# A change to a kernel

A Trainium2 kernel in raw Bass. Each change is traced through the code before it is run; then its result is given, and at the end why.

## The inputs

From the reference program:

~~~python
D_MODEL = 1024
BATCH = 1
SEQ = 512
DEPTH = 2
GROUP_WIDTH = 256
MIX_WIDTH = 4 * GROUP_WIDTH
NORM_EPS = 1e-6
SSM_HEADS = 4
SSM_HEAD_DIM = 64
SSM_GROUPS = 2
SSM_STATE = 64
SSM_CONV = 4
SSM_CHUNK = 128
SSM_XBC = SSM_HEADS * SSM_HEAD_DIM + 2 * SSM_GROUPS * SSM_STATE
SSM_IN = GROUP_WIDTH + SSM_XBC + SSM_HEADS
LRU_BLOCKS = 4
LRU_BLOCK_DIM = 64
LRU_CONV = 4
LRU_C = 8.0
LRU_IN = 2 * GROUP_WIDTH
RWKV_HEADS = 4
RWKV_HEAD_DIM = 64
RWKV_DECAY_LORA = 64
RWKV_ICLR_LORA = 64
RWKV_GATE_LORA = 128
RWKV_GN_EPS = 64e-5
RWKV_IN = 3 * GROUP_WIDTH + RWKV_DECAY_LORA + RWKV_ICLR_LORA + RWKV_GATE_LORA
NSA_HEADS = 4
NSA_HEAD_DIM = 64
NSA_CMP_STRIDE = 16
NSA_CMP_LEN = 2 * NSA_CMP_STRIDE
NSA_CMP_HIDDEN = 256
NSA_SEL_BLOCK = 64
NSA_SEL_TOPN = 16
NSA_WINDOW = 512
NSA_Q_BLOCK = 128
NSA_FORCE = 1e4
NSA_IN = NSA_HEADS * NSA_HEAD_DIM + 6 * NSA_HEAD_DIM + 3 * NSA_HEADS
N_IN = SSM_IN + LRU_IN + RWKV_IN + NSA_IN
PEER_HEADS = 8
PEER_NKEYS = 128
PEER_KEY_DIM = 128
~~~

The reference program's inputs, by name, type and shape:

~~~text
x: float32 [1, 512, 1024]
mix_norm: float32 [2, 1024]
w_in: float32 [2, 1024, 2960]
w_out: float32 [2, 1024, 1024]
ssm_conv_w: float32 [2, 4, 512]
ssm_conv_b: float32 [2, 512]
ssm_dt_bias: float32 [2, 4]
ssm_a_log: float32 [2, 4]
ssm_d: float32 [2, 4]
ssm_norm: float32 [2, 256]
lru_conv_w: float32 [2, 4, 256]
lru_conv_b: float32 [2, 256]
lru_wa: float32 [2, 4, 64, 64]
lru_ba: float32 [2, 4, 64]
lru_wi: float32 [2, 4, 64, 64]
lru_bi: float32 [2, 4, 64]
lru_lambda: float32 [2, 256]
rwkv_mu: float32 [2, 1024]
rwkv_w0: float32 [2, 256]
rwkv_w2: float32 [2, 64, 256]
rwkv_a0: float32 [2, 256]
rwkv_a2: float32 [2, 64, 256]
rwkv_g2: float32 [2, 128, 256]
rwkv_kk: float32 [2, 256]
rwkv_ka: float32 [2, 256]
rwkv_rk: float32 [2, 4, 64]
rwkv_ln_w: float32 [2, 256]
rwkv_ln_b: float32 [2, 256]
nsa_cmp_pos: float32 [2, 2, 32, 64]
nsa_cmp_w1: float32 [2, 2, 2048, 256]
nsa_cmp_w2: float32 [2, 2, 256, 64]
ffn_norm: float32 [2, 1024]
peer_wq: float32 [2, 1024, 2048]
peer_keys: float32 [2, 8, 2, 128, 128]
peer_u: float32 [2, 16384, 1024]
peer_v: float32 [2, 16384, 1024]
final_norm: float32 [1024]
~~~

## The kernel

This version passes the check below. Parts that the changes do not touch are left out, as marked.

~~~python
import math
from contextlib import ExitStack, contextmanager
import numpy as np
import concourse.bass as bass
from concourse import mybir
F32 = mybir.dt.float32
F32R = mybir.dt.float32r
U32 = mybir.dt.uint32
ALU = mybir.AluOpType
ACT = mybir.ActivationFunctionType
AX = mybir.AxisListType
P = 128
SEQ = 512
# ... lines 14 to 22 left out
T_Q, T_CMP, T_KSKW, T_VSVW = 19, 21, 22, 23
# ... lines 24 to 28 left out
    at = 0
# ... lines 30 to 40 left out
def stage(nc, *names):
    with ExitStack() as held:
        sems = {n: held.enter_context(nc.semaphore(n)) for n in names}
        with nc.Block() as block:
            yield block, sems
        engines = (nc.sync, nc.scalar, nc.vector, nc.tensor, nc.gpsimd)
        for n, s in enumerate(sems.values()):
            engines[n % len(engines)].sem_clear(s)
        nc.all_engine_barrier()
def in_order(engine, done):
    count = [0]
    def step(instruction):
        count[0] += 1
        instruction.then_inc(done, 1)
        engine.wait_ge(done, count[0])
    return step
def make_constants(nc, k, x):
    with stage(nc, "const_done", "x_in") as (block, s):
# ... lines 59 to 63 left out
        def _(pool):
            step = in_order(pool, s["const_done"])
            step(nc.gpsimd.memset(k.ones[:, :], 1.0))
            def keep(out, src, pattern, base, mult, op=ALU.is_ge, fill=0.0):
                step(nc.gpsimd.affine_select(out=out, in_=src, compare_op=op, fill=fill, base=base,
# ... lines 69 to 86 left out
def norm_and_transpose(nc, k, gain, hi, lo, weights, layer_tile, beside, late=None):
    ON_DVE = (2, 4, 6)
    with stage(nc, "weights_in", "beside_in", "zeroed", "squares", "dve_squares", "variance", "deviation", "inverse", "scaled", "turned",
               "hi_done", "late_act", "late_dve", "lo_done") as (block, s):
        @block.sync
        def _(sp):
            for dst, src in beside:
                sp.dma_start(dst, src).then_inc(s["beside_in"], 16)
# ... lines 95 to 98 left out
        if late is None:
            @block.gpsimd
            def _(pool):
                nc.gpsimd.memset(k.cols[:, :, 0:LEAD], 0.0).then_inc(s["zeroed"], 1)
# ... lines 103 to 119 left out
        def _(dve):
# ... lines 121 to 132 left out
            for b in range(DB):
# ... lines 134 to 136 left out
                nc.vector.scalar_tensor_tensor(out=lo[:, b, :], in0=k.bank[b][:, :], scalar=k.vec[:, gain + b:gain + b + 1],
                                               in1=hi[:, b, :].bitcast(F32), op0=ALU.mult, op1=ALU.subtract).then_inc(s["lo_done"], 1)
# ... lines 139 to 149 left out
def three_products(nc, out, left, right, first, last):
    nc.tensor.matmul(out, left[0], right[0], start=first, stop=False)
    nc.tensor.matmul(out, left[0], right[1], start=False, stop=False)
    return nc.tensor.matmul(out, left[1], right[0], start=False, stop=last)
def project(nc, k, weights, layer_tile, n_tiles, out, lead, x_hi, x_lo, beside=None):
    per = SLOTS
    trips = n_tiles // per
    with ExitStack() as held:
        w_hi = held.enter_context(nc.sbuf_tensor(f"w_hi{n_tiles}", [P, 2, DM], F32R))
        w_lo = held.enter_context(nc.sbuf_tensor(f"w_lo{n_tiles}", [P, 2, DM], F32R))
        with stage(nc, "tile_done", "act_out", "dve_out", "hi_done", "lo_done", *[f"weights_in{u}" for u in range(per)],
# ... lines 161 to 171 left out
            def _(sp):
                for u in range(per):
                    sp.sem_inc(loaded[u], 16)
# ... lines 175 to 180 left out
            def _(pe):
                def trip(it, last_trip):
                    for u in range(per):
                        pe.wait_ge(s["lo_done"], it * per + (u + 1))
                        pe.wait_ge(s["dve_out"] if u % 2 else s["act_out"], it * (per // 2) + (u // 2 + 1))
                        for b in range(DB):
                            c = slice(b * P, (b + 1) * P)
# ... lines 188 to 200 left out
            def place(it, u):
                at = it * per + u
                at = slice(at, at + 1) if isinstance(it, int) else bass.ds(at, 1)
                return out[:, at, lead:lead + SEQ].rearrange("p a t -> p (a t)")
            @block.scalar
            def _(act):
                def hi(it, u):
                    act.wait_ge(loaded[u % per], it * 16 + 16 * (u // per + 1))
                    nc.scalar.copy(w_hi[:, u % 2, :], k.ring[:, u % per, :]).then_inc(s["hi_done"], 1)
                act.sem_inc(s["act_out"], per // 2)
                hi(0, 0)
                hi(0, 1)
                def trip(it, last_trip):
                    for u in range(per):
# ... lines 215 to 217 left out
                        if u % 2 == 0:
                            nc.scalar.copy(place(it, u), k.bank[u][:, :]).then_inc(s["act_out"], 1)
# ... lines 220 to 223 left out
            def _(dve):
                def low(it, u):
                    dve.wait_ge(s["hi_done"], it * per + (u + 1))
                    nc.vector.tensor_tensor(w_lo[:, u % 2, :], k.ring[:, u % per, :], w_hi[:, u % 2, :].bitcast(F32),
                                            ALU.subtract).then_inc(s["lo_done"], 1)
                dve.sem_inc(s["dve_out"], per // 2)
# ... lines 230 to 241 left out
def lay_out(a):
    L = DEPTH
# ... lines 244 to 260 left out
    rows = lambda v: np.broadcast_to(v[:, None, :], (L, P, v.shape[1]))
    vecs = np.concatenate([
# ... lines 263 to 268 left out
        rows(a["ssm_dt_bias"]), rows(a["ssm_a_log"]),
# ... lines 270 to 288 left out
def conv(nc, k, step, out, tile, weight, bias):
    src = k.cols[:, tile, :]
    step(nc.vector.tensor_scalar(out, src[:, LEAD - 3:LEAD - 3 + SEQ], k.vec[:, weight:weight + 1],
                                 k.vec[:, bias:bias + 1], ALU.mult, ALU.add))
    for tap in range(1, 4):
        step(nc.vector.scalar_tensor_tensor(out=out, in0=src[:, LEAD - 3 + tap:LEAD - 3 + tap + SEQ],
# ... lines 295 to 307 left out
def ssd_mixer(nc, k, xbc, sz):
    H = SSD_HEADS
    with ExitStack() as held:
        def sb(name, shape):
            return held.enter_context(nc.sbuf_tensor(name, shape, F32))
        c_pad = sb("ssd_c_pad", [P, 2, SEQ])
        decay = k.wide[:, 2:4, :].rearrange("p a c -> p (a c)").rearrange("p (t h l) -> p t h l", t=TT, h=H)
        row_decay = k.xT[:, 0:4, :].rearrange("p t (h l) -> p t h l", h=H)
        scores = k.xT[:, 4:8, :].rearrange("p t (h l) -> p t h l", h=H)
# ... lines 317 to 326 left out
        with stage(nc, "dve_done",
                   "sums", "cs_out", "diffs", "exps", "row_exps", "turned", "xdt_ready", "c_ready", "gram",
# ... lines 329 to 331 left out
            def _(act):
# ... lines 333 to 337 left out
                nc.scalar.activation(to_end[:, :], to_end[:, :], ACT.Exp).then_inc(s["exps"], 1)
                act.wait_ge(s["diffs"], 2)
                nc.scalar.activation(decay, decay, ACT.Exp).then_inc(s["exps"], 1)
                for g in range(2):
                    act.wait_ge(s["gated"], g + 1)
                    nc.scalar.activation(k.xT[:, g, :], y[:, g, :], ACT.Square).then_inc(s["squared"], 1)
# ... lines 344 to 346 left out
            def _(dve):
                step = in_order(dve, s["dve_done"])
# ... lines 349 to 354 left out
                for t in range(TT):
                    dve.wait_ge(s["row_exps"], t + 1)
                    last = nc.vector.tensor_tensor(v4(to_end)[:, t, :],
                                                   k.bank[t][:, :].rearrange("p (h l) -> p h l", h=H)[:, :, P - 1],
                                                   v4(cs)[:, t, :], ALU.subtract)
                last.then_inc(s["diffs"], 1)
                for t in range(TT):
                    for h in range(H):
                        last = nc.vector.tensor_scalar(decay[:, t, h, :], k.bank[t][:, h * P:(h + 1) * P],
                                                       cs[:, t * H + h:t * H + h + 1], 0.0, ALU.subtract, ALU.min)
# ... lines 365 to 381 left out
                dve.wait_ge(s["exps"], 1)
# ... lines 383 to 386 left out
                dve.wait_ge(s["exps"], 2)
# ... lines 388 to 423 left out
            def _(pe):
                nc.tensor.matmul(k.bank[4][:, 0:TT * H], k.upper[:, :], da[:, :], start=True, stop=True).then_inc(s["sums"], 1)
# ... lines 426 to 459 left out
                for g in range(2):
                    pe.wait_ge(s["squared"], g + 1)
                    for t in range(TT):
                        last = nc.tensor.matmul(k.bank[0][:, g * TT + t:g * TT + t + 1], k.xT[:, g, t * P:(t + 1) * P], k.ones[:, 0:1],
# ... lines 464 to 472 left out
class MixersBeside:
# ... lines 474 to 479 left out
    def __init__(self, nc, k, held, xbc, silu_z):
        def sb(name, shape):
            return held.enter_context(nc.sbuf_tensor(name, shape, F32))
# ... lines 483 to 485 left out
        self.nc, self.k, self.step = nc, k, None
        self.xr, self.rate, self.gate_i, self.a = (k.wide[:, n, :].rearrange("p (i t) -> p i t", t=SEQ) for n in range(4))
        self.th, self.den, self.gel, self.scan = (k.xT[:, 2 * n:2 * n + 2, :] for n in range(4))
# ... lines 489 to 507 left out
    def scalar(self, act, s, tile):
# ... lines 509 to 512 left out
        if tile in (12, 13):
            i = tile - 12
            act.wait_ge(s["gates_sum"], i + 1)
            for n, (dst, b) in enumerate(((self.rate, "lru_ba"), (self.gate_i, "lru_bi"))):
# ... lines 517 to 539 left out
    def vector(self, dve, s, tile):
# ... lines 541 to 543 left out
        step, x_pad, xr, gate_i, den = self.step, self.x_pad, self.xr, self.gate_i, self.den
# ... lines 545 to 552 left out
        if tile == 7:
            for i in range(2):
                step(nc.vector.tensor_copy(x_pad[0:64, i, 0, :], xr[0:64, i, :]))
                step(nc.vector.tensor_copy(x_pad[64:128, i, 1, :], xr[64:128, i, :]))
                dve.sem_inc(s["x_ready"], 1)
        if tile in self.CONV_AFTER:
# ... lines 559 to 562 left out
            dve.sem_inc(s["conv_done"], 1)
# ... lines 564 to 612 left out
            step(nc.vector.tensor_tensor(k.mixed[:, 2:4, :], self.scan, self.gel, ALU.mult))
DECAY = math.exp(-0.5)
CH = 32
NCH = SEQ // CH
def rwkv_prepare(nc, k, r):
    pair = lambda ap: ap.rearrange("p i t -> p (i t)")
    mix = r.mix
    slot = lambda i: k.cols[:, i:i + 2, LEAD:LEAD + SEQ]
    vec = lambda name, i: k.vec[:, VEC[name] + i:VEC[name] + i + 1]
    shifted = k.cols[:, T_R:T_R + 8, LEAD - 1:LEAD - 1 + SEQ]
    now = k.cols[:, T_R:T_R + 8, LEAD:LEAD + SEQ]
    diff = k.cols[:, 0:8, LEAD:LEAD + SEQ]
    sig_w, a, bonus, g = k.xT[:, 6:8, :], k.xT[:, 2:4, :], k.xT[:, 0:2, :], k.xT[:, 4:6, :]
# ... lines 626 to 637 stand in the diff
            nc.scalar.activation(r.lpad[0:64, 0, :], mix[0:64, 6, :], ACT.Tanh).then_inc(s["lora_in"], 1)
            nc.scalar.activation(mix[:, 7, :], mix[:, 7, :], ACT.Sigmoid).then_inc(s["lora_in"], 1)
            for i in range(2):
                act.wait_ge(s["lora_out"], 3 * i + 1)
                nc.scalar.activation(sig_w[:, i, :], k.bank[i][:, :], ACT.Sigmoid, bias=vec("w0", i)).then_inc(s["gates"], 1)
                act.wait_ge(s["lora_out"], 3 * i + 2)
                nc.scalar.activation(a[:, i, :], k.bank[2 + i][:, :], ACT.Sigmoid, bias=vec("a0", i)).then_inc(s["gates"], 1)
            act.wait_ge(s["mixed_in"], 1)
            for i in range(2):
                nc.scalar.activation(kk[:, i, :], mix[:, 2 + i, :], ACT.Copy, scale=vec("kk", i)).then_inc(s["kk_ready"], 1)
            act.wait_ge(s["kk_ready"], 2)
            nc.scalar.activation(tmp, kk, ACT.Square).then_inc(s["kk_sq"], 1)
            act.wait_ge(s["lora_out"], 6)
            for i in range(2):
                nc.scalar.copy(g[:, i, :], k.bank[4 + i][:, :]).then_inc(s["gates"], 1)
            act.wait_ge(s["scanned"], 1)
            nc.scalar.activation(pdec, total, ACT.Exp, scale=-DECAY).then_inc(s["exps"], 1)
            nc.scalar.activation(inv, total, ACT.Exp, scale=DECAY).then_inc(s["exps"], 1)
# ... lines 656 to 668 stand in the diff
            def mixed(i):
                step(nc.vector.scalar_tensor_tensor(out=mix[:, i, :], in0=diff[:, i, :], scalar=vec("mu", i),
                                                    in1=now[:, i, :], op0=ALU.mult, op1=ALU.add))
            def low_rank_inputs():
                mixed(6)
                mixed(7)
                dve.wait_ge(s["zeroed"], 1)
                nc.vector.tensor_copy(r.lpad[64:128, 1, :], mix[64:128, 6, :]).then_inc(s["padded"], 1)
                dve.wait_ge(s["padded"], 1)
            for tiles in (slice(6, 8), slice(0, 6)):
                step(nc.vector.tensor_tensor(diff[:, tiles, :], shifted[:, tiles, :], now[:, tiles, :], ALU.subtract))
                if tiles.start == 6:
                    low_rank_inputs()
            for i in (2, 3, 0, 1, 4, 5):
                mixed(i)
                if i == 3:
                    dve.sem_inc(s["mixed_in"], 1)
            dve.wait_ge(s["kk_sum"], 1)
            nc.vector.tensor_scalar(k.dt[:, :], k.bank[6][:, 0:4 * TT], 1e-30, None, ALU.max).then_inc(s["kk_var"], 1)
# ... lines 688 to 691 left out
            nc.vector.tensor_tensor(prev, total, sig_w, ALU.subtract).then_inc(s["scanned"], 1)
            step(nc.vector.tensor_scalar(k.stat[:, 16:18], k.vec[:, VEC["ka"]:VEC["ka"] + 2], -1.0, 1.0, ALU.mult, ALU.add))
            for i in range(2):
                step(nc.vector.tensor_scalar(bonus[:, i, :], a[:, i, :], vec("ka", i), k.stat[:, 16 + i:17 + i], ALU.mult, ALU.add))
            dve.wait_ge(s["kk_dev"], 1)
            step(nc.vector.tensor_scalar(k.dt[:, :], k.dt[:, :], 1e-12, None, ALU.max))
            nc.vector.reciprocal(k.dt[:, :], k.dt[:, :]).then_inc(s["kk_inv"], 1)
            step(nc.vector.tensor_tensor(mix[:, 2:4, :], mix[:, 2:4, :], bonus, ALU.mult))
            for i in range(2):
                dve.wait_ge(s["kk_wide"], i + 1)
                step(nc.vector.tensor_tensor(kk[:, i, :], kk[:, i, :], k.bank[6 + i][:, :], ALU.mult))
            for i in range(2):
                nc.vector.scalar_tensor_tensor(out=tmp[:, i, :], in0=mix[:, i, :], scalar=vec("rk", i),
                                               in1=mix[:, 2 + i, :], op0=ALU.mult, op1=ALU.mult).then_inc(s["rk_ready"], 1)
# ... lines 706 to 717 stand in the diff
                dve.wait_ge(s["rk_sum"], i + 1)
                step(nc.vector.tensor_tensor(bonus[:, i, :], k.bank[i][:, :], mix[:, 4 + i, :], ALU.mult))
        @block.tensor
        def _(pe):
            pe.wait_ge(s["lora_in"], 2)
            for i in range(2):
                for n, rhs in ((0, r.lpad[:, 0, :]), (1, r.lpad[:, 1, :]), (2, mix[:, 7, :])):
                    w = k.lora[:, (n // 2) * 256 + i * P:(n // 2) * 256 + (i + 1) * P]
                    nc.tensor.matmul(k.bank[2 * n + i][:, :], w, rhs, start=True, stop=True).then_inc(s["lora_out"], 1)
            pe.wait_ge(s["kk_sq"], 1)
            for i in range(2):
                for t in range(TT):
# ... lines 730 to 733 left out
            pe.wait_ge(s["kk_inv"], 1)
            for i in range(2):
# ... lines 736 to 740 left out
                last.then_inc(s["kk_wide"], 1)
            pe.wait_ge(s["rk_ready"], 2)
            for i in range(2):
                nc.tensor.matmul(k.bank[i][:, :], k.same[64][:, :], tmp[:, i, :], start=True, stop=True).then_inc(s["rk_sum"], 1)
def rwkv_chunks(nc, k, r):
    N, NT, A16, A32, B, C, D, N2, N2T, INT, IN2 = m = [r.m[:, i, :, :] for i in range(11)]
    IN4, XT, T, Q, W, T2, Q2, Q3 = m[8], m[0], m[7], m[1], m[9], m[10], m[8], m[7]
    of_pair = lambda i: slice(2 * i, 2 * i + 2)
    mid = lambda i: (k.bank[3 * i], k.bank[3 * i + 1], k.bank[3 * i + 2], k.bank[6 + i])
    two = lambda bank, at: bank[:, at:at + 256].rearrange("p (h t) -> p h t", h=2)
    bc = lambda mask: mask.unsqueeze(1).to_broadcast([P, 2, P])
    ident2 = bc(k.ident[:, :])
    PE_STEPS = ("gram", "n2", "n4", "tq", "bv", "w", "tq2", "w2", "q3", "ut", "ta", "local")
    DVE_STEPS = ("n", "int", "n2", "a_d", "in4", "b_c", "t", "tq2", "q3", "rg", "h")
    ACT_STEPS = ("turn", "n2t", "xt", "q", "bv", "w", "w2", "u", "y")
# ... lines 756 to 762 stand in the diff
        act_did = lambda e, i, name, t: after(e, s[f"act_kept{i}"], ACT_STEPS, name, t)
        pool_did = lambda e, i, name, t: after(e, s[f"pool_kept{i}"], POOL_STEPS, name, t)
        pairs = range(2)
        @block.tensor
        def _(pe):
            mm = nc.tensor.matmul
            def turn(i, t):
                c = slice(t * P, (t + 1) * P)
# ... lines 771 to 776 stand in the diff
            for i in pairs:
# ... lines 778 to 791 stand in the diff
                    act_did(pe, i, "turn", t)
                    for h, o, q in of_heads(i):
                        mm(X[:, o], NT[:, h, :], N[:, h, :], start=True, stop=True)
                        last = mm(V[:, o], N[:, h, :], NT[:, h, :], start=True, stop=True)
                    last.then_inc(s[f"product{i}"], 1)
                for i in pairs:
                    X, Y, Z, V = mid(i)
                    dve_did(pe, i, "n2", t)
                    act_did(pe, i, "n2t", t)
                    for h, o, q in of_heads(i):
                        mm(X[:, o], N2T[:, h, :], N2[:, h, :], start=True, stop=True)
                        last = mm(V[:, o], IN2[:, h, :], INT[:, h, :], start=True, stop=True)
                    last.then_inc(s[f"product{i}"], 1)
                for i in pairs:
                    X, Y, Z, V = mid(i)
                    dve_did(pe, i, "in4", t)
                    act_did(pe, i, "xt", t)
                    for h, o, q in of_heads(i):
                        mm(Y[:, o], XT[:, h, :], IN4[:, h, :], start=True, stop=True)
                        last = mm(X[:, o], IN4[:, h, :], XT[:, h, :], start=True, stop=True)
                    last.then_inc(s[f"product{i}"], 1)
                for i in pairs:
                    X, Y, Z, V = mid(i)
                    dve_did(pe, i, "b_c", t)
                    for h, o, q in of_heads(i):
                        last = mm(V[:, q], B[:, h, :], r.vT[:, h, :], start=True, stop=True)
                    last.then_inc(s[f"product{i}"], 1)
                for i in pairs:
                    X, Y, Z, V = mid(i)
                    dve_did(pe, i, "t", t)
                    for h, o, q in of_heads(i):
                        last = mm(Z[:, o], A16[:, h, :], T[:, h, :], start=True, stop=True)
                    last.then_inc(s[f"product{i}"], 1)
                for i in pairs:
                    X, Y, Z, V = mid(i)
                    act_did(pe, i, "w", t)
                    for h, o, q in of_heads(i):
                        mm(Y[:, o], Q[:, h, :], W[:, h, :], start=True, stop=True)
                        last = mm(X[:, o], W[:, h, :], Q[:, h, :], start=True, stop=True)
                    last.then_inc(s[f"product{i}"], 1)
                for i in pairs:
                    X, Y, Z, V = mid(i)
                    dve_did(pe, i, "tq2", t)
                    for h, o, q in of_heads(i):
                        last = mm(Z[:, o], A32[:, h, :], T2[:, h, :], start=True, stop=True)
                    last.then_inc(s[f"product{i}"], 1)
                for i in pairs:
                    X, Y, Z, V = mid(i)
                    act_did(pe, i, "w2", t)
                    for h, o, q in of_heads(i):
                        last = mm(V[:, o], W[:, h, :], Q2[:, h, :], start=True, stop=True)
                    last.then_inc(s[f"product{i}"], 1)
                for i in pairs:
                    X, Y, Z, V = mid(i)
                    dve_did(pe, i, "q3", t)
                    act_did(pe, i, "bv", t)
                    for h, o, q in of_heads(i):
                        last = mm(Z[:, o], Q3[:, h, :], r.bva[:, h, :], start=True, stop=True)
                    last.then_inc(s[f"product{i}"], 1)
                    if t < TT - 1:
                        turn(i, t + 1)
                for i in pairs:
                    X, Y, Z, V = mid(i)
                    act_did(pe, i, "u", t)
                    pool_did(pe, i, "beta_v", t)
                    for h, o, q in of_heads(i):
                        mm(Y[q, 0:P], r.taT[:, h, :], D[:, h, :], start=True, stop=True)
                        mm(Y[q, P:3 * P], r.taT[:, h, :], r.beta_c[:, h, :, :].rearrange("p c d -> p (c d)"), start=True, stop=True)
                        mm(Z[q, 0:P], r.vT[:, h, :], C[:, h, :], start=True, stop=False)
                        last = mm(Z[q, 0:P], r.uT[:, h, :], D[:, h, :], start=False, stop=True)
                    last.then_inc(s[f"product{i}"], 1)
                for i in pairs:
                    X, Y, Z, V = mid(i)
                    pool_did(pe, i, "u", t)
                    for h, o, q in of_heads(i):
                        mm(X[q, 0:256], r.kapT[:, h, :], r.v_c[:, h, :, :].rearrange("p c d -> p (c d)"), start=True, stop=False)
                        last = mm(X[q, 0:256], r.betT[:, h, :], r.u_c[:, h, :, :].rearrange("p c d -> p (c d)"), start=False, stop=True)
                    last.then_inc(s[f"product{i}"], 1)
        @block.vector
        def _(dve):
            step = in_order(dve, s["dve_done"])
# ... lines 873 to 875 left out
            step(nc.vector.tensor_tensor(mk[:, 2, :], k.same[16][:, :], k.same[8][:, :], ALU.subtract))
            step(nc.vector.tensor_tensor(mk[:, 2, :], mk[:, 2, :], k.strict[:, :], ALU.mult))
            step(nc.vector.tensor_tensor(mk[:, 3, :], k.same[32][:, :], k.same[16][:, :], ALU.subtract))
# ... lines 879 to 881 left out
            tt = nc.vector.tensor_tensor
            for t in range(TT):
                c = slice(t * P, (t + 1) * P)
                for i in pairs:
                    X, Y, Z, V = mid(i)
                    hh = of_pair(i)
                    pe_did(dve, i, "gram", t)
                    step(tt(N[:, hh, :], two(X, 0), bc(mk[:, 0, :]), ALU.mult))
                    tt(NT[:, hh, :], two(Y, 0), bc(mk[:, 1, :]), ALU.mult).then_inc(s[f"dve_kept{i}"], 1)
                    dve_did(dve, i, "n", t)
                    tt(INT[:, hh, :], NT[:, hh, :], ident2, ALU.add).then_inc(s[f"dve_kept{i}"], 1)
                for i in pairs:
                    X, Y, Z, V = mid(i)
# ... lines 895 to 897 left out
                    tt(IN2[:, hh, :], two(X, 0), ident2, ALU.add).then_inc(s[f"dve_kept{i}"], 1)
                    tt(A16[:, hh, :], two(Y, 0), bc(mk[:, 2, :]), ALU.mult)
                    tt(A32[:, hh, :], two(Y, 0), bc(mk[:, 3, :]), ALU.mult)
                    tt(D[:, hh, :], two(Y, 256), bc(mk[:, 5, :]), ALU.mult).then_inc(s[f"dve_kept{i}"], 1)
                for i in pairs:
                    X, Y, Z, V = mid(i)
                    hh = of_pair(i)
                    pe_did(dve, i, "n4", t)
                    tt(IN4[:, hh, :], two(X, 0), ident2, ALU.add).then_inc(s[f"dve_kept{i}"], 1)
                    tt(B[:, hh, :], two(Z, 0), bc(mk[:, 4, :]), ALU.mult)
                    tt(C[:, hh, :], two(Z, 256), bc(mk[:, 5, :]), ALU.mult).then_inc(s[f"dve_kept{i}"], 1)
                for i in pairs:
                    X, Y, Z, V = mid(i)
                    pe_did(dve, i, "tq", t)
                    nc.vector.tensor_copy(T[:, of_pair(i), :], two(Y, 0)).then_inc(s[f"dve_kept{i}"], 1)
                for i in pairs:
                    X, Y, Z, V = mid(i)
                    hh = of_pair(i)
                    act_did(dve, i, "q", t)
                    pe_did(dve, i, "tq2", t)
                    step(tt(T2[:, hh, :], T[:, hh, :], two(Y, 0), ALU.subtract))
                    tt(Q2[:, hh, :], Q[:, hh, :], two(X, 0), ALU.subtract).then_inc(s[f"dve_kept{i}"], 1)
                for i in pairs:
                    X, Y, Z, V = mid(i)
                    hh = of_pair(i)
                    pe_did(dve, i, "q3", t)
                    dve_did(dve, i, "tq2", t)
                    tt(Q3[:, hh, :], Q2[:, hh, :], two(V, 0), ALU.subtract).then_inc(s[f"dve_kept{i}"], 1)
                if t == 0:
                    dve.wait_ge(s["zeroed"], 1)
# ... lines 928 to 934 stand in the diff
                        last = tt(r.G(i, t)[q, :, q], k.ident[q, q].unsqueeze(1).to_broadcast([64, 4, 64]), gp[q, :, :], ALU.subtract)
                    last.then_inc(s[f"dve_kept{i}"], 1)
                for i in pairs:
                    X, Y, Z, V = mid(i)
                    pe_did(dve, i, "local", t)
                    hp = X[:, 0:256].rearrange("p (c v) -> p c v", c=4)
                    for e in range(2):
                        q = slice(64 * e, 64 * e + 64)
                        last = tt(r.H(i, t)[q, :, q], hp[q, :, :], r.p_end[q, i, 4 * t:4 * t + 4].unsqueeze(2).to_broadcast([64, 4, 64]), ALU.mult)
                    last.then_inc(s[f"dve_kept{i}"], 1)
        @block.scalar
        def _(act):
            step = in_order(act, s["act_done"])
            cp = nc.scalar.copy
            heads = lambda bank, at: bank[:, at:at + P].rearrange("p (h d) -> p h d", h=2)
            for t in range(TT):
                c = slice(t * P, (t + 1) * P)
                for i in pairs:
                    X, Y, Z, V = mid(i)
# ... lines 954 to 957 left out
                    step(cp(r.bva[:, hh, 64:128], heads(V, 0)))
                    step(cp(r.betT[:, hh, :], heads(V, P)))
                    step(cp(r.kapT[:, hh, :], heads(V, 2 * P)))
                    cp(r.vT[:, hh, :], heads(V, 3 * P)).then_inc(s[f"act_kept{i}"], 1)
                for name, after_step, dst, at in (("n2t", "n2", N2T, 3), ("xt", "n4", XT, 3), ("q", "tq", Q, 0)):
                    for i in pairs:
                        pe_did(act, i, after_step, t)
                        cp(dst[:, of_pair(i), :], two(mid(i)[at], 0)).then_inc(s[f"act_kept{i}"], 1)
                for i in pairs:
                    pe_did(act, i, "bv", t)
                    cp(r.bva[:, of_pair(i), 0:64], heads(mid(i)[3], 0)).then_inc(s[f"act_kept{i}"], 1)
                for after_step in ("w", "w2"):
                    for i in pairs:
                        pe_did(act, i, after_step, t)
                        cp(W[:, of_pair(i), :], two(mid(i)[2], 0)).then_inc(s[f"act_kept{i}"], 1)
                for i in pairs:
                    hh, Z = of_pair(i), mid(i)[2]
                    pe_did(act, i, "ut", t)
                    step(nc.scalar.activation(r.uT[:, hh, :], two(Z, 0)[:, :, 0:64], ACT.Copy, scale=-1.0))
                    cp(r.taT[:, hh, :], two(Z, 0)[:, :, 64:128]).then_inc(s[f"act_kept{i}"], 1)
                for i in pairs:
                    pe_did(act, i, "ta", t)
                    cp(k.mixed[:, 4 + i, c], mid(i)[2][:, 0:P]).then_inc(s[f"act_kept{i}"], 1)
        @block.gpsimd
        def _(pool):
            rows = k.same[32][:, :].rearrange("p (c w) -> p c w", w=CH)[:, :, 0]
            def spread(dst, src, i):
                for h in range(2 * i, 2 * i + 2):
                    last = nc.gpsimd.tensor_tensor(dst[:, h, :, :], src[:, h, :].unsqueeze(1).to_broadcast([P, 4, 64]),
                                                   rows.unsqueeze(2).to_broadcast([P, 4, 64]), ALU.mult)
                return last
            nc.gpsimd.memset(k.cols[:, 0:16, LEAD:LEAD + SEQ], 0.0).then_inc(s["zeroed"], 1)
            for t in range(TT):
                for i in pairs:
                    act_did(pool, i, "turn", t)
                    spread(r.beta_c, r.betT, i)
                    spread(r.v_c, r.vT, i).then_inc(s[f"pool_kept{i}"], 1)
                for i in pairs:
                    act_did(pool, i, "u", t)
                    spread(r.u_c, r.uT, i).then_inc(s[f"pool_kept{i}"], 1)
def rwkv_mixer(nc, k, r):
    with ExitStack() as held:
# ... lines 1000 to 1010 stand in the diff
            rwkv_prepare(nc, k, r)
        r.m = sb("rw_m", [P, 11, 4, P])
        r.bva = sb("rw_bva", [P, 4, P])
        r.betT = sb("rw_betT", [P, 4, 64])
        r.kapT = sb("rw_kapT", [P, 4, 64])
        r.vT = sb("rw_vT", [P, 4, 64])
        r.uT = sb("rw_uT", [P, 4, 64])
        r.taT = sb("rw_taT", [P, 4, 64])
        r.beta_c = sb("rw_beta_c", [P, 4, 4, 64])
        r.v_c = sb("rw_v_c", [P, 4, 4, 64])
        r.u_c = sb("rw_u_c", [P, 4, 4, 64])
        rwkv_chunks(nc, k, r)
NBLK = 32
def attention(nc, k, a):
# ... lines 1025 to 1030 left out
    S, X, PT = 3, 3, 2
    with stage(nc, "dve_done", "pool_done", "bias_ready", "moved", "keys_ready", "values_turned", "values_ready",
               "gate_ready", "scores", "read", "biased", "exps", "inverse", "scaled", "turned", "kept", "summed", "w1_in",
# ... lines 1034 to 1043 left out
        def _(pool):
# ... lines 1045 to 1052 left out
            for u, (qt, h, br) in enumerate(units):
# ... lines 1054 to 1058 left out
        def _(dve):
            step = in_order(dve, s["dve_done"])
# ... lines 1061 to 1068 left out
            for u, (qt, h, br) in enumerate(units):
# ... lines 1070 to 1079 left out
                if u >= 1:
                    dve.wait_ge(s["exps"], u)
# ... lines 1082 to 1084 left out
                elif u in gather:
                    v, half = gather[u]
                    q, at = slice(64 * v, 64 * v + 64), LEAD + 16 * half
                    src = k.cols[q, T_CMP, at:at + 31 * 16].rearrange("p (n j) -> p j n", j=16)
                    pos = k.vec[q, VEC["pos"] + 16 * half:VEC["pos"] + 16 * half + 16].unsqueeze(2).to_broadcast([64, 16, 31])
                    nc.vector.tensor_tensor(a.blocks[q, v, 16 * half:16 * half + 16, 0:31], src, pos, ALU.add).then_inc(s["blocks_ready"], 1)
            dve.wait_ge(s["exps"], n)
# ... lines 1092 to 1096 left out
        def _(act):
            nc.scalar.activation(a.gate[:, :, :], k.smallT[:, :, 4:16], ACT.Sigmoid).then_inc(s["gate_ready"], 1)
            for i in range(n + 2):
                if i < n:
                    act.wait_ge(s["biased"], i + 1)
                    w = a.weights[:, i % X, 0:width(i)]
                    nc.scalar.activation(w, w, ACT.Exp, bias=a.neg_max[:, i:i + 1],
                                         accum_out=a.total[:, i:i + 1]).then_inc(s["exps"], 1)
                u = i - 2
                if u >= 0:
# ... lines 1107 to 1109 left out
                    nc.scalar.copy(a.turned[:, u % PT, 0:width(u)], k.bank[3 + u % PT][:, 0:width(u)]).then_inc(s["kept"], 1)
# ... lines 1111 to 1151 left out
def carry_and_compressed(nc, k, r, a, w_out):
    H = 4
    y = k.mixed[:, 4:6, :]
    bonus, g = k.xT[:, 0:2, :], k.xT[:, 4:6, :]
    dev, sq = k.wide[:, 2, :].rearrange("p (i t) -> p i t", t=SEQ), k.wide[:, 3, :].rearrange("p (i t) -> p i t", t=SEQ)
    M = a.w1[:, 0:2 * NCH * P].rearrange("p (i c v) -> p i c v", i=2, v=P)
    with ExitStack() as held:
        def sb(name, shape):
            return held.enter_context(nc.sbuf_tensor(name, shape, F32))
# ... lines 1161 to 1171 left out
        with stage(nc, "dve_done", "carried", "stepped", "y_done", "y_ready", "mean_sum", "dev_ready", "squares", "var_sum",
                   "var_ready", "root", "inverse", "var_wide", "dist_ready", "hidden_ready", "kv_sum", "kv_ready",
                   "scores", "shifted", "exps", "weights_ready", "turned", "kept", "summed", "rows_in") as (block, s):
# ... lines 1175 to 1184 left out
            def _(dve):
                step = in_order(dve, s["dve_done"])
                rows = lambda t: t[:, :, :].unsqueeze(2).to_broadcast([P, TT, H, NBLK])
# ... lines 1188 to 1197 left out
                def compressed(c):
# ... lines 1199 to 1205 left out
                    if c == 3:
# ... lines 1207 to 1211 left out
                        dve.sem_inc(s["kv_ready"], 1)
# ... lines 1213 to 1219 left out
                    if c == 8:
                        step(nc.vector.tensor_tensor(w[:, :, :, :], w[:, :, :, :], rows(hide), ALU.add))
                        step(nc.vector.tensor_reduce(out=mx[:, :], in_=flat, axis=AX.X, op=ALU.max))
                    if c == 9:
                        nc.vector.tensor_tensor(flat, flat, mx[:, :].unsqueeze(2).to_broadcast([P, TT * H, NBLK]), ALU.subtract).then_inc(s["shifted"], 1)
                    if c == 11:
                        dve.wait_ge(s["exps"], 1)
                        step(nc.vector.tensor_tensor(w[:, :, :, :], w[:, :, :, :], rows(valid), ALU.mult))
# ... lines 1228 to 1263 left out
            def _(act):
# ... lines 1265 to 1268 left out
                nc.scalar.activation(flat, flat, ACT.Exp).then_inc(s["exps"], 1)
# ... lines 1270 to 1275 left out
            def _(pe):
# ... lines 1277 to 1298 left out
                for c in range(1, NCH):
# ... lines 1300 to 1304 left out
                    for i in range(2):
                        last = nc.tensor.matmul(k.bank[4 + i][:, c * CH:(c + 1) * CH], M[:, i, c, :],
                                                r.rho[:, i, c * CH:(c + 1) * CH], start=True, stop=True)
# ... lines 1308 to 1334 left out
def nsa_mixer(nc, k, r, A, l):
    with ExitStack() as held:
        def sb(name, shape):
            return held.enter_context(nc.sbuf_tensor(name, shape, F32))
        a = Named()
        row = lambda name: A[name][bass.ds(l, 1), :, :].rearrange("a p c -> (a p) c")
# ... lines 1341 to 1345 left out
        with ExitStack() as first:
            fb = lambda name, shape: first.enter_context(nc.sbuf_tensor(name, shape, F32))
# ... lines 1348 to 1350 left out
            a.alibi = [k.xT[:, n, :] for n in (2, 3, 6, 7)]
# ... lines 1352 to 1358 left out
def output_projection(nc, k, A, l):
    with ExitStack() as held:
        def sb(name, shape):
            return held.enter_context(nc.sbuf_tensor(name, shape, F32R))
        w_hi, w_lo = sb("out_w_hi", [P, 2, DM]), sb("out_w_lo", [P, 2, DM])
        m_hi, m_lo = sb("out_m_hi", [P, 2, SEQ]), sb("out_m_lo", [P, 2, SEQ])
        with stage(nc, "block_done", "hi_done", "lo_done", "added", "weights_in0", "weights_in1", "weights_in2", "weights_in3") as (block, s):
            loaded = (s["weights_in0"], s["weights_in1"], s["weights_in2"], s["weights_in3"])
            @block.sync
            def _(sp):
                for c in range(SLOTS):
                    sp.sem_inc(loaded[c], 16)
# ... lines 1371 to 1374 left out
            def _(act):
                for c in range(DB):
# ... lines 1377 to 1379 left out
                    nc.scalar.copy(m_hi[:, c % 2, :], k.mixed[:, c, :])
                    nc.scalar.copy(w_hi[:, c % 2, :], k.ring[:, c % SLOTS, :]).then_inc(s["hi_done"], 1)
            @block.tensor
            def _(pe):
                for c in range(DB):
                    pe.wait_ge(s["lo_done"], c + 1)
                    for t in range(TT):
                        for half in range(2):
                            token, o = slice(t * P, (t + 1) * P), slice(half * 512, (half + 1) * 512)
# ... lines 1389 to 1392 left out
            def _(dve):
                for c in range(DB):
                    dve.wait_ge(s["hi_done"], c + 1)
                    nc.vector.tensor_tensor(m_lo[:, c % 2, :], k.mixed[:, c, :], m_hi[:, c % 2, :].bitcast(F32), ALU.subtract)
                    nc.vector.tensor_tensor(w_lo[:, c % 2, :], k.ring[:, c % SLOTS, :], w_hi[:, c % 2, :].bitcast(F32),
                                            ALU.subtract).then_inc(s["lo_done"], 1)
                dve.wait_ge(s["block_done"], DB)
                for t in range(TT):
                    for half in range(2):
                        o = slice(half * 512, (half + 1) * 512)
# ... lines 1403 to 1435 left out
def steps_until(beat):
# ... lines 1437 to 1440 left out
    first = chosen // 3
    if beat <= TILES_AT - 4:
        return first + (beat - chosen) * 3 // 4
    first += (TILES_AT - 4 - chosen) * 3 // 4
    if beat <= TILES_AT:
        return first + beat - (TILES_AT - 4)
    first += 4
    return first + (min(beat, BEATS) - TILES_AT) * (STEPS - first) // TILES
# ... lines 1449 to 1470 left out
def query_and_rank(nc, k, p, A, l, x_hi, x_lo, w_hi, w_lo):
    tiles = 2 * HEADS
    with stage(nc, "tile_done", "q_out", "scores", "ranked", "dve_done", "hi_done", "lo_done", "gain_in", "x_ready",
# ... lines 1474 to 1483 left out
        def _(act):
            def high(n):
                if n >= SLOTS:
                    act.wait_ge(loaded[n % SLOTS], 16 * (n // SLOTS))
                nc.scalar.copy(w_hi[:, n % 2, :], k.ring[:, n % SLOTS, :]).then_inc(s["hi_done"], 1)
            high(0)
            high(1)
            for n in range(tiles):
# ... lines 1492 to 1496 left out
                nc.scalar.copy(p.q[:, n % 2, :], k.bank[n % 4][:, :]).then_inc(s["q_out"], 1)
        @block.gpsimd
        def _(pool):
            for n in range(tiles):
                pool.wait_ge(s["hi_done"], n + 1)
                nc.gpsimd.tensor_tensor(w_lo[:, n % 2, :], k.ring[:, n % SLOTS, :], w_hi[:, n % 2, :].bitcast(F32),
                                        ALU.subtract).then_inc(s["lo_done"], 1)
# ... lines 1504 to 1508 left out
        def _(pe):
# ... lines 1510 to 1517 left out
            for n in range(tiles):
# ... lines 1519 to 1521 left out
                for b in range(DB):
                    c = slice(b * P, (b + 1) * P)
# ... lines 1524 to 1530 left out
        def _(dve):
            mark, settle = counted(dve, s["dve_done"])
# ... lines 1533 to 1550 left out
def choose_chunk(nc, k, p, s, dve, mark, settle, t):
# ... lines 1552 to 1556 left out
    sums = p.sums[:, :, :, :].rearrange("p h a b -> p (h a b)")[:, 0:HEADS * PAIRS].rearrange("p (h n) -> p h n", h=HEADS)
    for at, rows, cols in ((0, slice(0, 4), TOP), (4 * TOP, slice(4, TOP), 4)):
        n = rows.stop - rows.start
        mark(nc.vector.tensor_tensor(sums[:, :, at:at + n * cols].rearrange("p h (a b) -> p h a b", b=cols),
                                     best[:, :, 0, rows].unsqueeze(3).to_broadcast([P, HEADS, n, cols]),
# ... lines 1562 to 1565 left out
    for first in range(0, HEADS, 4):
        heads = range(first, first + 4)
# ... lines 1568 to 1584 left out
    nc.vector.tensor_tensor(gate, p.top[:, :, :], p.top[:, :, 0:1].to_broadcast([P, HEADS, TOP]), ALU.subtract).then_inc(s["shifted"], 1)
# ... lines 1586 to 1619 left out
    if sparse:
        mark(nc.vector.tensor_scalar(chosen[:, 1, :], chosen[:, 1, :], k.first_row[:, 0:1], None, ALU.add))
        settle()
        nc.vector.scalar_tensor_tensor(out=p.rows[:, t, :], in0=chosen[:, 0, :], scalar=float(P), in1=chosen[:, 1, :],
# ... lines 1624 to 1626 left out
    dve.wait_ge(s["exps"], nth + 1)
# ... lines 1628 to 1634 left out
def experts(nc, k, p, A, l):
    with stage(nc, "dve_done", "shifted", "exps", "indexed", "chosen", "turned", "kept", "hot1", "hot2", "hot1_act", "spread", "copied",
# ... lines 1637 to 1642 left out
        u_raw = k.xT[:, :, :].rearrange("p b t -> p (b t)").rearrange("p (n c) -> p n c", n=U_RING)
# ... lines 1644 to 1693 left out
        def _(pool):
            def gather(n):
# ... lines 1696 to 1700 left out
                nc.gpsimd.indirect_dma_start(out=p.slots[:, n % ROW_SLOTS, :], out_offset=None, in_=A["peer_uv"],
                                             in_offset=bass.IndirectOffsetOnAxis(ap=p.rows[:, t, pick:pick + 1], axis=0),
# ... lines 1703 to 1729 left out
        def _(pe):
# ... lines 1731 to 1737 left out
            def spread_quad(q):
# ... lines 1739 to 1746 left out
                last.then_inc(s["spread"], 1)
# ... lines 1748 to 1802 left out
        def _(act):
            def exps(t):
                gate = p.gate[:, t, :] if t < SPARSE else p.chosen[:, 2, :]
                act.wait_ge(s["shifted"], ORDER.index(t) + 1)
                nc.scalar.activation(gate, gate, ACT.Exp).then_inc(s["exps"], 1)
# ... lines 1808 to 1830 left out
            def copy_quad(q):
                g = q // 4
                act.wait_ge(s["spread"], q + 1)
# ... lines 1834 to 1863 left out
        def _(dve):
            mark, settle = counted(dve, s["dve_done"])
            def hots(q):
                if q % (QUADS // 2) == 0:
                    dve.wait_ge(s["kept"], q // (QUADS // 2) + 1)
                if q >= 2:
                    dve.wait_ge(s["spread"], q - 1)
# ... lines 1871 to 1950 left out
def peer(nc, k, A, l, gates):
    with ExitStack() as held:
        def sb(name, shape, dt=F32):
            return held.enter_context(nc.sbuf_tensor(name, shape, dt))
# ... lines 1955 to 1960 left out
        with ExitStack() as first:
            def fb(name, shape, dt=F32):
                return first.enter_context(nc.sbuf_tensor(name, shape, dt))
# ... lines 1964 to 1972 left out
        p.sums = sb("peer_sums", [P, HEADS, TOP, TOP])
# ... lines 1974 to 1980 left out
        p.rows = sb("peer_rows", [P, SPARSE, PICKS], U32)
# ... lines 1982 to 1992 left out
def final_norm(nc, k, A, out):
    with stage(nc, "gain_in", "squares", "variance", "deviation", "dve_done", "normed", "stored") as (block, s):
        @block.sync
        def _(sp):
            sp.dma_start(k.xT[:, 0:2, :].rearrange("p a c -> p (a c)"), A["final_norm"].to_broadcast([P, DM])).then_inc(s["gain_in"], 16)
# ... lines 1998 to 2022 left out
def program(nc, A, out):
    ctx = ExitStack()
    with ctx:
        def sb(name, shape, dt=F32):
            return ctx.enter_context(nc.sbuf_tensor(name, shape, dt))
        k = Named()
        k.h = sb("h", [P, TT, DM])
        k.xT = sb("xT", [P, DB, SEQ])
# ... lines 2031 to 2044 left out
        k.same = {b: sb(f"same{b}", [P, P]) for b in (8, 16, 32, 64)}
# ... lines 2046 to 2049 left out
        k.bank = [ctx.enter_context(nc.psum_tensor(f"bank{i}", [P, 512], F32)) for i in range(8)]
# ... lines 2051 to 2053 left out
        with nc.Fori(0, DEPTH) as l:
            with ExitStack() as held:
                k.cols = held.enter_context(nc.sbuf_tensor("cols", [P, N_COLS, LEAD + SEQ], F32))
# ... lines 2057 to 2086 left out
~~~

## The check

Each version is built for the chip and then run in the instruction-level simulator with its race detector on. The run must end, and the outputs must be finite and agree with the reference within bounds. A version can fail by a data race, a semaphore race, a deadlock, NaN or inf, wrong values, a read of memory that it has not written, or a refusal by the build. The simulator fills memory that was never written with NaN and refuses most reads of bytes that still belong to an earlier tile.

## Change 1, to the kernel above

~~~diff
--- before.py
+++ after.py
@@ -626,12 +626,10 @@
     total, inv, prev, tmp, kk = slot(0), slot(2), slot(4), slot(6), slot(8)
     pdec = slot(10)
     with stage(nc, "dve_done", "mixed_in", "padded", "lora_in", "lora_out", "gates", "kk_ready", "kk_sq", "kk_sum",
-               "kk_var", "kk_dev", "kk_inv", "kk_wide", "scanned", "exps", "rk_ready", "rk_sum", "zeroed", "operands", "spread") as (block, s):
+               "kk_var", "kk_dev", "kk_inv", "kk_wide", "scanned", "exps", "rk_ready", "rk_sum", "zeroed") as (block, s):
         @block.gpsimd
         def _(pool):
             nc.gpsimd.memset(r.lpad[:, :, :], 0.0).then_inc(s["zeroed"], 1)
-            nc.gpsimd.memset(r.b_pad[:, :, :, :].rearrange("p i n t -> p (i n t)"), 0.0).then_inc(s["zeroed"], 1)
-            nc.gpsimd.memset(r.a_pad[:, :, :, :].rearrange("p i n t -> p (i n t)"), 0.0).then_inc(s["zeroed"], 1)
         @block.scalar
         def _(act):
             act.wait_ge(s["padded"], 1)
@@ -656,13 +654,6 @@
             nc.scalar.activation(prev, prev, ACT.Exp, scale=-DECAY).then_inc(s["exps"], 1)
             act.wait_ge(s["kk_var"], 1)
             nc.scalar.activation(k.dt[:, :], k.dt[:, :], ACT.Sqrt).then_inc(s["kk_dev"], 1)
-            act.wait_ge(s["zeroed"], 3)
-            for n, (pad, at, src) in enumerate(((r.b_pad, 0, r.beta), (r.a_pad, 0, r.alpha), (r.a_pad, 2, r.rho))):
-                act.wait_ge(s["operands"], n + 1)
-                for i in range(2):
-                    for e in range(2):
-                        q = slice(64 * e, 64 * e + 64)
-                        nc.scalar.copy(pad[q, i, at + e, :], src[q, i, :]).then_inc(s["spread"], 1)
         @block.vector
         def _(dve):
             step = in_order(dve, s["dve_done"])
@@ -706,12 +697,9 @@
             dve.wait_ge(s["exps"], 3)
             step(nc.vector.tensor_tensor(a, a, kk, ALU.mult))
             step(nc.vector.tensor_tensor(r.beta, a, inv, ALU.mult))
-            dve.sem_inc(s["operands"], 1)
             step(nc.vector.tensor_tensor(r.alpha, kk, prev, ALU.mult))
-            dve.sem_inc(s["operands"], 1)
             dve.wait_ge(s["rk_ready"], 2)
-            step(nc.vector.tensor_tensor(r.rho, mix[:, 0:2, :], pdec, ALU.mult))
-            dve.sem_inc(s["operands"], 1)
+            step(nc.vector.tensor_tensor(r.rho_raw, mix[:, 0:2, :], pdec, ALU.mult))
             step(nc.vector.tensor_tensor(r.kappa, mix[:, 2:4, :], inv, ALU.mult))
             step(nc.vector.tensor_copy(r.p_end[:, :, :], pdec.rearrange("p i (c w) -> p i c w", w=CH)[:, :, :, CH - 1]))
             for i in range(2):
@@ -756,7 +744,7 @@
     POOL_STEPS = ("beta_v", "u")
     def after(engine, sem, steps, name, t):
         engine.wait_ge(sem, t * len(steps) + steps.index(name) + 1)
-    with stage(nc, "zeroed", "dve_done", "act_done",
+    with stage(nc, "zeroed", "dve_done", "act_done", "half_gram",
                *[f"{name}{i}" for i in range(2) for name in ("turned", "product", "dve_kept", "act_kept", "pool_kept")]) as (block, s):
         pe_did = lambda e, i, name, t: after(e, s[f"product{i}"], PE_STEPS, name, t)
         dve_did = lambda e, i, name, t: after(e, s[f"dve_kept{i}"], DVE_STEPS, name, t)
@@ -771,6 +759,8 @@
                 for n, src in enumerate((r.alpha, r.beta, r.kappa, r.mix[:, 4:6, :])):
                     last = nc.tensor.transpose(k.bank[6 + i][:, n * P:(n + 1) * P], src[:, i, c], k.ident[:, :])
                 last.then_inc(s[f"turned{i}"], 1)
+            rows = lambda e: slice(64 * e, 64 * e + 64)
+            heads_of = lambda bank, e: bank[:, :].rearrange("p (n e t) -> p n e t", n=2, e=2)[:, :, e, :]
             def of_heads(i):
                 for e in range(2):
                     yield 2 * i + e, slice(e * P, (e + 1) * P), slice(64 * e, 64 * e + 64)
@@ -778,14 +768,34 @@
                 turn(i, 0)
             for t in range(TT):
                 c = slice(t * P, (t + 1) * P)
-                for i in pairs:
-                    X, Y, Z, V = mid(i)
-                    if t:
-                        dve_did(pe, i, "h", t - 1)
-                        act_did(pe, i, "y", t - 1)
-                    mm(X[:, 0:256], r.alpha[:, i, c], r.b_pad[:, i, :, c], start=True, stop=True)
-                    mm(Y[:, :], r.beta[:, i, c], r.a_pad[:, i, :, c], start=True, stop=True)
-                    mm(Z[:, :], r.kappa[:, i, c], r.a_pad[:, i, :, c], start=True, stop=True).then_inc(s[f"product{i}"], 1)
+                for first, second in ((0, 1), (1, 0)):
+                    again = first == 1
+                    if t and not again:
+                        for i in pairs:
+                            dve_did(pe, i, "rg", t - 1)
+                    if again:
+                        pe.wait_ge(s["half_gram"], 6 * t + 2)
+                    for i, e in ((first, 0), (second, 1)):
+                        last = mm(heads_of(mid(i)[1], e), r.beta[rows(e), i, c], r.ar[rows(e), i, :, c], start=True, stop=True)
+                        if not again:
+                            last.then_inc(s["half_gram"], 1)
+                    if t and not again:
+                        for i in pairs:
+                            act_did(pe, i, "y", t - 1)
+                    if again:
+                        pe.wait_ge(s["half_gram"], 6 * t + 4)
+                    for i, e in ((first, 0), (second, 1)):
+                        last = mm(heads_of(mid(i)[2], e), r.kappa[rows(e), i, c], r.ar[rows(e), i, :, c], start=True, stop=True)
+                        if not again:
+                            last.then_inc(s["half_gram"], 1)
+                    if t and not again:
+                        for i in pairs:
+                            dve_did(pe, i, "h", t - 1)
+                    if again:
+                        pe.wait_ge(s["half_gram"], 6 * t + 6)
+                    for i, e in ((first, 0), (second, 1)):
+                        last = mm(mid(i)[0][:, e * P:(e + 1) * P], r.alpha[rows(e), i, c], r.beta[rows(e), i, c], start=True, stop=True)
+                        last.then_inc(s[f"product{i}"] if again else s["half_gram"], 1)
                 for i in pairs:
                     X, Y, Z, V = mid(i)
                     dve_did(pe, i, "n", t)
@@ -928,7 +938,7 @@
                 for i in pairs:
                     X, Y, Z, V = mid(i)
                     pe_did(dve, i, "ta", t)
-                    step(tt(r.rho[:, i, c], r.rho[:, i, c], Y[:, 0:P], ALU.subtract))
+                    step(tt(r.rho[:, i, c], r.rho_raw[:, i, c], Y[:, 0:P], ALU.subtract))
                     gp = Y[:, P:3 * P].rearrange("p (c v) -> p c v", c=4)
                     for e in range(2):
                         q = slice(64 * e, 64 * e + 64)
@@ -1000,11 +1010,11 @@
         def sb(name, shape):
             return held.enter_context(nc.sbuf_tensor(name, shape, F32))
         r.mix = k.wide[:, :, :].rearrange("p a c -> p (a c)").rearrange("p (i t) -> p i t", t=SEQ)
-        r.rho, r.kappa, r.beta, r.alpha = r.mix[:, 0:2, :], r.mix[:, 2:4, :], k.xT[:, 2:4, :], k.xT[:, 6:8, :]
+        r.rho, r.kappa, r.beta = r.mix[:, 0:2, :], r.mix[:, 2:4, :], k.xT[:, 2:4, :]
         r.G = lambda i, t: k.cols[:, 4 * i + t, LEAD:LEAD + SEQ].rearrange("p (c v) -> p c v", v=P)
         r.H = lambda i, t: k.cols[:, 8 + 4 * i + t, LEAD:LEAD + SEQ].rearrange("p (c v) -> p c v", v=P)
-        r.a_pad = sb("rw_a_pad", [P, 2, 4, SEQ])
-        r.b_pad = sb("rw_b_pad", [P, 2, 2, SEQ])
+        r.ar = sb("rw_ar", [P, 2, 2, SEQ])
+        r.alpha, r.rho_raw = r.ar[:, :, 0, :], r.ar[:, :, 1, :]
         r.masks = sb("rw_masks", [P, 6, P])
         with ExitStack() as first:
             r.lpad = first.enter_context(nc.sbuf_tensor("rw_lpad", [P, 2, SEQ], F32))
~~~

### Trace

1. The hunks, in order.
   - `rwkv_prepare` stage: semaphores `operands` and `spread` go, as do the Pool memsets of `b_pad` and `a_pad`.
   - Scalar engine: the wait for `zeroed` 3 and the copies into the pads go.
   - Vector engine: three `sem_inc(s["operands"], 1)` go, and the product of `mix[:, 0:2, :]` and `pdec` lands in `r.rho_raw`.
   - `rwkv_chunks` stage: adds `half_gram`.
   - PE: adds `rows` and `heads_of`. The gram becomes two passes of 64-row matmuls over banks X, Y, Z, with waits on `rg`, `y`, `h` and `half_gram`.
   - Vector `rg`: reads `rho_raw`, writes `rho`.
   - `rwkv_mixer`: `ar` `[P, 2, 2, SEQ]` replaces both pads; `alpha` and `rho_raw` are its views.

2. Removed Pool memsets. `zeroed` now reaches 1, not 3. The remaining printed wait is `dve.wait_ge(s["zeroed"], 1)`, which only needs the first memset, of `lpad`. The one wait for 3 is deleted with its block, so nothing waits for an increment that never comes.

3. Removed Scalar spread. The waits that leave are `zeroed` 3 and `operands` 1 to 3; they guarded only the pad copies. No printed line of this stage waits on `spread`. The Sqrt before it still has its own `kk_var` wait. That hunk carries no other order.

4. Who writes `ar` before PE reads it? `step(nc.vector.tensor_tensor(r.alpha, kk, prev, ALU.mult))` fills plane 0 for all 128 partitions, both pairs and 512 columns. `r.rho_raw` fills plane 1 likewise. Views and operands are all `[P, 2, 512]`. The stage ends with `all_engine_barrier()` before `rwkv_chunks` starts. `kk`, `prev` and `pdec` are guarded by `exps` 3 as before. No hole stays in `ar`.

5. Is `r.rho` still complete for its later reader? It remains `mix[:, 0:2, :]`, which holds plain mixed values until `rg`. Then `tt(r.rho[:, i, c], r.rho_raw[:, i, c], Y[:, 0:P], ALU.subtract)` writes it for t = 0..3 and i = 0, 1: 8 blocks of 128 columns, which is every byte. `carry_and_compressed` reads it after that stage. The former in-place subtraction gave the same number. The `tmp` products that need the old `mix[:, 0:2, :]` belong to the previous stage.

6. Does the layout agree with the readers? The old Y had four blocks: alpha head 0, alpha head 1, rho head 0, rho head 1. `heads_of` views a bank as `(n e t)` with n=2, e=2, t=128, so head e goes to columns e·128 and 256+e·128, n picking alpha or rho. Thus `two(Y, 0)` is alpha for both heads and `two(Y, 256)` is rho. Z is alike, and X gets head e at e·128. The padded rows were zeros, so contracting 64 rows gives the same sums.

7. Operand legality: lhsT is `[64, 128]`, rhs `[64, 2, 128]`, both starting at partition 0 or at 64. The output is `[128, 2, 128]`, 256 fp32 within one 2 KiB bank, its partitions taken by dim 0. Row starts 0 and 64 are allowed positions according to the Trainium skill's TensorE page. K=64 gives row tiles 0 and 64, so the two heads can run concurrently.

8. Can two row tiles hit one bank together? The PSUM page makes that a collision and leaves it to software. First pass: Y0 e0 (bank 1), Y1 e1 (bank 4), Z0 e0 (2), Z1 e1 (5), X0 e0 (0), X1 e1 (3): six distinct banks. Second pass: Y1 e0 and Y0 e1 go to the banks whose other row tile was used earlier. Between them stands `pe.wait_ge(s["half_gram"], 6 * t + 2)`. Z waits for 6t+4 and X for 6t+6.

9. Counts. The first pass increments `half_gram` twice each for Y, Z and X, six per t. The second pass increments `product{i}` in X only. For t=0 the waits are 2, 4, 6; for t=2 they are 14, 16, 18; for t=3 they are 20, 22, 24, the final total. Can another increment meet the wait for 2, such as Z0's? Matmuls complete in program order per the TensorE page, so the first two are always Y's. All six are issued before the first of these waits, so PE cannot block itself.

10. `product` counts. In the last X loop, (1, 0) increments `product1` and (0, 1) increments `product0`: one each, matching "gram" in `PE_STEPS`. `product0` is on X0 e1, which follows Y0 e1 and Z0 e1; the e0 halves were waited for through `half_gram`. `product1` follows Y1 e0 and Z1 e0 likewise. When Vector reads after gram, both heads have landed.

11. Start flags: the second head's `start=True` clears written-bits over the bank for the first head's columns. Bits go, not data, and each product here is complete in one matmul with `stop=True`, so nothing accumulates on the cleared columns.

12. Reuse across t. The old gram waited for `h` and `y` ahead of everything; now Y waits only for `rg` of both pairs. Y's readers at t-1 are Vector's `a_d`, `t`, `tq2` and `rg`, all at or before `rg`; the Scalar's printed reads use X, Z and V. Z's last readers are `ut` and `y`, the latter waited on; Vector's B and C come before `rg`. X's readers are Scalar `q`, before `y`, and Vector `h`, waited on. For `rg` the value is 11(t-1)+10: 10 at t=1, and 32 at t=3. Each second-pass write follows the first-pass waits for both pairs on the same queue.

13. Could these waits close a cycle? `rg` needs PE's "ta"; `y` needs "ta"; `h` needs "local". PE issues all three steps for t-1 before gram t. Neither Vector nor Scalar needs gram t to finish t-1. No cycle forms.

14. Later writers in the same banks: "n2" writes X after `n`, which follows gram. "tq" writes Y only after `in4`, behind `a_d`. "tq2" writes Z after `t`, behind `b_c`. Those orders are untouched. V is used by `turn` alone among the neighbours.

15. Space falls: 16 KiB and 8 KiB per partition go, 8 KiB comes. The change leaves no printed use of the old pads. Lines left out could hold one; this is not guessed at.

16. Weighing: no step leaves a fault open. The riskiest new access is the second head's matmul into a bank written by the other row tile; `half_gram` at 6t+2, 6t+4 and 6t+6 closes it. The forecast is that the version passes.

Verdict before the run: it passes the check (chance of passing: 86 in 100).

### Result

The version passed the check. It also gave the right result on a Trainium2 chip.

## Why change 1 passed

A near version failed with a data race:

~~~text
PsumBankConflict: PSUM bank conflict (core 0): PE WRITE(bank4) and the earlier PE WRITE(bank4) both use PSUM bank 4, partitions 0-31, and nothing orders them: the earlier instruction is PE instruction #742 and engine PE is only synchronized with PE instructions through #732. PSUM collision: two Tensor Engine matmuls from different row tiles (stationary operands at SBUF partitions 64 and 0, tiling mode 64x128) write the same PSUM bank quadrant (partitions 0-127 and 0-127) without ordering. The PE array runs different row tiles of one tiling mode concurrently; on trn2 this is NRT error 1004 (PSUM_COLLISION) at 4 or more fp32 columns per matmul and silently wrong sums at 1-2 columns.
[cut]
~~~

From that version to this one:

~~~diff
--- before.py
+++ after.py
@@ -745,5 +745,5 @@
     def after(engine, sem, steps, name, t):
         engine.wait_ge(sem, t * len(steps) + steps.index(name) + 1)
-    with stage(nc, "zeroed", "dve_done", "act_done",
+    with stage(nc, "zeroed", "dve_done", "act_done", "half_gram",
                *[f"{name}{i}" for i in range(2) for name in ("turned", "product", "dve_kept", "act_kept", "pool_kept")]) as (block, s):
         pe_did = lambda e, i, name, t: after(e, s[f"product{i}"], PE_STEPS, name, t)
@@ -770,21 +770,31 @@
                 c = slice(t * P, (t + 1) * P)
                 for first, second in ((0, 1), (1, 0)):
-                    if t and first == 0:
+                    again = first == 1
+                    if t and not again:
                         for i in pairs:
                             dve_did(pe, i, "rg", t - 1)
+                    if again:
+                        pe.wait_ge(s["half_gram"], 6 * t + 2)
                     for i, e in ((first, 0), (second, 1)):
-                        mm(heads_of(mid(i)[1], e), r.beta[rows(e), i, c], r.ar[rows(e), i, :, c], start=True, stop=True)
-                    if t and first == 0:
+                        last = mm(heads_of(mid(i)[1], e), r.beta[rows(e), i, c], r.ar[rows(e), i, :, c], start=True, stop=True)
+                        if not again:
+                            last.then_inc(s["half_gram"], 1)
+                    if t and not again:
                         for i in pairs:
                             act_did(pe, i, "y", t - 1)
+                    if again:
+                        pe.wait_ge(s["half_gram"], 6 * t + 4)
                     for i, e in ((first, 0), (second, 1)):
-                        mm(heads_of(mid(i)[2], e), r.kappa[rows(e), i, c], r.ar[rows(e), i, :, c], start=True, stop=True)
-                    if t and first == 0:
+                        last = mm(heads_of(mid(i)[2], e), r.kappa[rows(e), i, c], r.ar[rows(e), i, :, c], start=True, stop=True)
+                        if not again:
+                            last.then_inc(s["half_gram"], 1)
+                    if t and not again:
                         for i in pairs:
                             dve_did(pe, i, "h", t - 1)
+                    if again:
+                        pe.wait_ge(s["half_gram"], 6 * t + 6)
                     for i, e in ((first, 0), (second, 1)):
                         last = mm(mid(i)[0][:, e * P:(e + 1) * P], r.alpha[rows(e), i, c], r.beta[rows(e), i, c], start=True, stop=True)
-                        if first == 1:
-                            last.then_inc(s[f"product{i}"], 1)
+                        last.then_inc(s[f"product{i}"] if again else s["half_gram"], 1)
                 for i in pairs:
                     X, Y, Z, V = mid(i)
~~~

The riskiest point is the second pass of the gram. `for first, second in ((0, 1), (1, 0))` gives bank 4 (`mid(1)[1]`) first the head at rows 64, then the head at rows 0. That is two row tiles in one PSUM bank. The PSUM skill page leaves their ordering to software, and the message states the same rule.

`pe.wait_ge(s["half_gram"], 6 * t + 2)` keeps this right. Each first-pass matmul increments `half_gram` once, so 2, 4 and 6 per t stand for Y, Z and X finished. Matmuls complete in program order by the TensorE page, so the first two increments are Y's.

The near version differs in the `half_gram` semaphore, its waits and its increments. Its message names two PE writes to bank 4, stationary operands at partitions 64 and 0, tiling mode 64x128, with PE synchronized only through #732 while the earlier write is #742. It prints no id for the later write; the pair is likely Y1's e=1 of the first pass and Y1's e=0 of the second. Being on one queue did not order them.

Across chunks, the waits on `rg`, `y` and `h` cover the earlier readers of Y, Z and X. This version also gave the right result on a chip; the near version on a chip is not run.

The trace in hindsight. The forecast was right, and step 8 decided it, with steps 9 and 10 for the counts.

Step 4, "`kk`, `prev` and `pdec` are guarded by `exps` 3": not `kk`, whose last write is Vector's own under `step`.

Step 7, "rhs `[64, 2, 128]`" and "256 fp32": X has rhs `[64, 128]` and 128 columns.

Step 12, "Y's readers at t-1 are" and "X's readers are": Y omits the `NT` product; X omits `N`, `N2`, `IN2`, `IN4` and `Q2`. All precede `rg`.

Step 13, "PE issues all three steps": the PE steps it names are two, "ta" and "local"; both are issued before gram t, so no cycle forms.

Step 14, ""tq2" writes Z after `t`": that is "w"; "tq2" writes Y and X. "V is used by `turn` alone": "n2" writes V right after the gram.

Step 15 left unprinted uses of the pads open; the passing build and run settle that.

To carry over. When zero-padded matmuls are split into half-row matmuls of one tiling mode that write the same PSUM bank quadrant, check that a wait that covers the first row tile's completion, or an explicit drain, stands before the other row tile writes there, since PE queue order alone does not satisfy the rule.
